# A change to a kernel

A Trainium2 kernel in raw Bass. Each change is traced through the code before it is run; then its result is given, and at the end why.

## The inputs

From the reference program:

~~~python
D_MODEL = 1024
BATCH = 1
SEQ = 256
DEPTH = 2
DEC_BATCH = 8
DEC_SEQ = 1
PAST_LEN = 2048
PAGE_SIZE = 128
N_EVEN = (DEPTH + 1) // 2
N_ODD = DEPTH // 2
ALPHA = (2 * DEPTH) ** 0.25
BETA = (8 * DEPTH) ** -0.25
LN_EPS = 1e-5
MIX_WIDTH = D_MODEL
A_HEADS = 4
A_DK = 128
A_DV = 128
A_WIDTH = A_HEADS * A_DV
A_CHUNK = 64
B_WIDTH = MIX_WIDTH - A_WIDTH
POOL_SIZES = (2, 4, 8, 16)
B_GROUPS = len(POOL_SIZES)
B_GW = B_WIDTH // B_GROUPS
POOL_CTX = max(POOL_SIZES) - 1
IN_A_WIDTH = 2 * A_HEADS * A_DK + 2 * A_WIDTH + B_WIDTH
C_HEADS = 16
C_KV_HEADS = 2
C_GROUP = C_HEADS // C_KV_HEADS
C_HD = 64
WINDOW = 128
C_SCALE = C_HD ** -0.5
IN_C_WIDTH = (C_HEADS + 2 * C_KV_HEADS) * C_HD
N_MEM = 256
M_HEADS = 4
M_HD = D_MODEL // M_HEADS
M_SCALE = M_HD ** -0.5
PEER_HEADS = 8
N_KEYS = 128
N_EXPERTS = N_KEYS * N_KEYS
PEER_DQ = 256
PEER_TOPK = 16
PEER_BLOCK = 128
kernel_name = 'hybrid_hgrn2_pool_swa_peer_step'
F32 = jnp.float32
~~~

The reference program's inputs, by name, type and shape:

~~~text
x_prompt: float32 [1, 256, 1024]
x_sample: float32 [8, 1, 1024]
mem_prompt: float32 [1, 256, 1024]
state_hgrn: float32 [1, 8, 4, 128, 128]
state_pool: float32 [1, 8, 15, 512]
cache_swa_k: float32 [1, 8, 128, 2, 64]
cache_swa_v: float32 [1, 8, 128, 2, 64]
cache_mem_k: float32 [2, 8, 256, 4, 256]
cache_mem_v: float32 [2, 8, 256, 4, 256]
w_in_a: float32 [1, 1024, 2560]
hgrn_gamma: float32 [2, 512]
hgrn_norm_g: float32 [1, 512]
pool_w: float32 [1, 4, 128, 128]
pool_scale: float32 [1, 512]
w_out_a: float32 [1, 1024, 1024]
w_in_c: float32 [1, 1024, 1280]
attn_sinks: float32 [1, 16]
w_out_c: float32 [1, 1024, 1024]
mem_wq: float32 [2, 1024, 1024]
mem_wkv: float32 [2, 1024, 2048]
mem_wo: float32 [2, 1024, 1024]
peer_wq: float32 [2, 1024, 2048]
peer_subkeys: float32 [2, 8, 2, 128, 128]
peer_u: float32 [2, 16384, 1024]
peer_v: float32 [2, 16384, 1024]
ln_g: float32 [2, 3, 1024]
ln_b: float32 [2, 3, 1024]
~~~

## The kernel

This version passes the check below. Parts that the changes do not touch are left out, as marked.

~~~python
from contextlib import ExitStack
import concourse.bass as bass
from concourse import mybir
F32 = mybir.dt.float32
F32R = mybir.dt.float32r
F16 = mybir.dt.float16
U32 = mybir.dt.uint32
ALU = mybir.AluOpType
ACT = mybir.ActivationFunctionType
AX = mybir.AxisListType.X
P = 128
D = 1024
DC = D // P
TP = 256
TS = 8
T = TP + TS
TX = T + 2
LAYERS = 2
# ... lines 19 to 22 left out
CHUNK = 64
LEVELS = tuple(1 << i for i in range(6))
# ... lines 25 to 28 left out
HD = 64
MH = 4
MHD = 256
NMEM = 256
PH = 8
TOPK = 16
NKEYS = 128
LOWEST = -3.0e38
SLOTS = 4
HC = DC // 2
# ... lines 39 to 46 left out
        step = Step(nc, io, top)
# ... lines 48 to 61 left out
class Step:
# ... lines 63 to 77 left out
        self.squares, self.slab_hi = self.pair("squares", [P, DC, T], "slab_hi", [P, 2, DC, P])
        self.ps = top.enter_context(nc.psum_tensor("banks", [P, 8, 512], F32))
        self.slab_ready = [nc.alloc_semaphore(f"slab_ready{s}") for s in range(SLOTS)]
        self.product_done = nc.alloc_semaphore("projection_product_done")
        self.slab_hi_ready = nc.alloc_semaphore("projection_slab_hi_ready")
        self.slab_lo_ready = [nc.alloc_semaphore(f"projection_slab_lo{g}_ready") for g in range(2)]
        self.half_product_done = nc.alloc_semaphore("projection_half_product_done")
# ... lines 85 to 88 left out
        self.v_split = nc.alloc_semaphore("v_half_slab_split")
# ... lines 90 to 100 left out
        for layer in range(LAYERS):
# ... lines 102 to 126 left out
    def sem(self, name):
        s = self.nc.alloc_semaphore(name)
        self.layer_sems.append(s)
        return s
    def link(self, engine, name, instruction, wait=True):
        sem = {"vector": self.vector_done, "scalar": self.scalar_done, "gpsimd": self.gpsimd_done}[name]
        self.count[name] += 1
        instruction.then_inc(sem, 1)
        if wait:
            engine.wait_ge(sem, self.count[name])
# ... lines 137 to 147 left out
    def load_until(self, sp, end):
        for n in range(self.loaded, min(end, len(self.slabs))):
            _, _, src, k = self.slabs[n]
            self.slot_free(sp, n)
            sp.dma_start(self.ring[:, n % SLOTS, :], src[k]).then_inc(self.slab_ready[n % SLOTS], 16)
        self.loaded = max(self.loaded, min(end, len(self.slabs)))
# ... lines 154 to 174 left out
    def load_values(self, sp, layer, b, part):
        sp.dma_start(self.cache[1][:, b], self.io["cache_v"][layer, b]).then_inc(self.values_loaded[part], 16)
# ... lines 177 to 180 left out
            def _(sp):
                sp.wait_ge(self.stored, 16 * self.stores)
# ... lines 183 to 192 stand in the diff
            else:
                act.wait_ge(step.product_done, step.product_count(n - 2))
        cs = slice(g * HC, (g + 1) * HC)
        nc.scalar.activation(step.slab_hi[:, (k + 1) % 2, cs], step.slab(n)[:, cs], ACT.Copy).then_inc(step.slab_hi_ready, 1)
def split_low(step, engine, n, halves):
    nc, k = step.nc, step.split_number[n]
    for g in halves:
        cs = slice(g * HC, (g + 1) * HC)
        engine.wait_ge(step.slab_hi_ready, 2 * k + g + 1)
        (nc.gpsimd if engine is nc.gpsimd else nc.vector).tensor_tensor(
            step.ring_lo[:, n % SLOTS, cs], step.slab(n)[:, cs], step.slab_hi[:, (k + 1) % 2, cs].bitcast(F32),
            ALU.subtract).then_inc(step.slab_lo_ready[g], 1)
def slabs_split(step, pool, n, halves=(0,)):
    for g in halves:
        pool.wait_ge(step.slab_lo_ready[g], step.split_number[n] + 1)
def product(step, pe, n, bank, s_part=None, operand=None, width=T, between=None, s_from=0, s_ahead=None):
    nc, k = step.nc, step.split_number[n]
    xh, xl = operand or step.operand
    wh, wl = step.slab_hi[:, (k + 1) % 2], step.ring_lo[:, n % SLOTS]
    out = step.ps[:, bank, 0:width]
    for c in range(DC):
        if c % HC == 0:
            pe.wait_ge(step.slab_lo_ready[c // HC], k + 1)
        if s_part is not None and c >= s_from:
            pe.wait_ge(s_part, c + 1 - s_from)
        if s_ahead is not None and c < s_from:
            pe.wait_ge(s_ahead, c + 1)
        nc.tensor.matmul(out, wh[:, c, :], xh[:, c, :], start=(c == 0), stop=False)
        nc.tensor.matmul(out, wh[:, c, :], xl[:, c, :], start=False, stop=False)
        last = nc.tensor.matmul(out, wl[:, c, :], xh[:, c, :], start=False, stop=(c == DC - 1))
        if c == HC - 1:
            last.then_inc(step.half_product_done, 1)
        if between is not None and c == between[0]:
            between[1]()
    last.then_inc(step.product_done, 1)
QUERY_BANKS = 6
MEAN_BANK, VAR_BANK = 6, 7
class Fold:
    def __init__(self, step, layer, which, count, room, split=0, chunks=0, operand=None, first_bank=3, mixed=(None, None)):
        self.operand, self.first_bank = operand or step.operand, first_bank
        self.mixed_written, self.ahead_split = mixed
        self.step, self.layer, self.which, self.count, self.split, self.chunks = step, layer, which, count, split, chunks
        self.base = step.used
        self.query = self.base + DC
        number_slabs(step, self.base, DC + count)
        self.tag = tag = f"{'mixer' if which == 0 else 'cross'}_{layer}"
        self.sub = layer * 3 + which
        part = lambda n, k: room[:, n * T:(n + k) * T]
        self.squares = part(0, DC).rearrange("p (c t) -> p c t", c=DC)
        self.total, self.square_sum, self.minus_mean = part(DC, 1), part(DC + 1, 1), part(DC + 2, 1)
        self.rstd_q = part(DC + 3, 1)
        self.columns = room[:, (DC + 4) * T:(DC + 4) * T + 2 * count].rearrange("p (k w) -> p k w", w=2)
        self.mixed_hi = step.sem(f"mixed_chunk_hi_ready_{tag}")
        self.mixed_lo = step.sem(f"mixed_chunk_split_{tag}")
        self.res = step.sem(f"residual_chunk_ready_{tag}")
        self.added = step.sem(f"residual_chunk_added_{tag}")
        self.scaled_hi = step.sem(f"scaled_chunk_hi_ready_{tag}")
        self.scaled_lo = step.sem(f"scaled_chunk_split_{tag}")
        self.mean = step.sem(f"mean_ready_{tag}")
        self.centred = step.sem(f"centred_chunk_ready_{tag}")
        self.squared = step.sem(f"squared_chunk_ready_{tag}")
        self.summed = step.sem(f"squares_added_{tag}")
        self.var = step.sem(f"variance_ready_{tag}")
        self.std = step.sem(f"deviation_ready_{tag}")
        self.rstd_ready = step.sem(f"reciprocal_ready_{tag}")
        self.cols = step.sem(f"query_scale_shift_columns_copied_{tag}")
        self.read = step.sem(f"query_chunk_read_{tag}")
        self.corrected = step.sem(f"query_chunk_corrected_{tag}")
        self.shifted = step.sem(f"query_chunk_shifted_{tag}")
# ... lines 262 to 267 left out
    def tensor(self, pe, late=None):
        step, nc = self.step, self.step.nc
        mean, var = step.ps[:, MEAN_BANK, 0:T], step.ps[:, VAR_BANK, 0:T]
# ... lines 271 to 276 left out
        for j in range(DC):
            if j >= 3:
                pe.wait_ge(self.res, j - 2)
            product(step, pe, self.base + j, j % 3, self.mixed_lo if j == 0 and self.chunks < DC else None, self.operand,
                    between=late if j == 0 else None, s_from=self.chunks, s_ahead=self.ahead_split if j == 0 else None)
# ... lines 282 to 294 left out
    def scalar(self, act, result, scale, after, before_last=None):
        step, nc = self.step, self.step.nc
# ... lines 297 to 351 left out
    def vector(self, dve, result, scale, after, ready=None):
        step, nc = self.step, self.step.nc
# ... lines 354 to 415 left out
        step, nc = self.step, self.step.nc
# ... lines 417 to 432 left out
    nc, io, ps = step.nc, step.io, step.ps
    L = f"_{layer}"
# ... lines 435 to 441 left out
    step.big = at("expert_activations", [P, NKEYS, T], 0)
# ... lines 443 to 453 left out
    xh, xl = step.operand
# ... lines 455 to 462 left out
        room = step.squares[:].rearrange("p c t -> p (c t)")[:, 0:2 * D]
# ... lines 464 to 753 left out
class MemoryProducts:
    def __init__(self, step, layer, base, mem, bank):
        self.step, self.base, self.mem, self.bank_of = step, base, mem, bank
        self.values_T = None
        self.read = step.sem(f"memory_chunk_copied{layer}")
        self.copied = step.sem(f"memory_value_chunk_copied{layer}")
        self.turned = step.sem(f"memory_value_chunk_transposed{layer}")
    def bank(self, k):
        return self.step.ps[:, self.bank_of + k % 2, :]
# ... lines 763 to 769 stand in the diff
        nc = self.step.nc
        pe.wait_ge(self.copied, k - DC + 1)
        for m in range(NMEM // P):
            last = nc.tensor.transpose(self.bank(k)[:, NMEM + m * P:NMEM + (m + 1) * P],
                                       self.values_T[:, k % 2, m * P:(m + 1) * P], self.step.ident)
        last.then_inc(self.turned, 1)
    def copy(self, act, k):
        step, nc = self.step, self.step.nc
        act.wait_ge(step.product_done, step.product_count(self.base + k))
        if k < DC:
            nc.scalar.activation(step.mem_k[:, k, :], self.bank(k)[:, 0:NMEM], ACT.Copy).then_inc(self.read, 1)
        else:
            nc.scalar.activation(self.values_T[:, k % 2, :], self.bank(k)[:, 0:NMEM], ACT.Copy).then_inc(self.copied, 1)
    def copy_transposed(self, act, k):
        if k < DC:
            return
        step, nc = self.step, self.step.nc
        act.wait_ge(self.turned, k - DC + 1)
        out = step.mem_v[:, :, (k - DC) * P:(k - DC + 1) * P]
        nc.scalar.activation(out, self.bank(k)[:, NMEM:2 * NMEM].rearrange("p (m f) -> p m f", m=NMEM // P),
                             ACT.Copy).then_inc(self.read, 1)
def hgrn_pool_mixer(step, layer):
    nc, io, ps = step.nc, step.io, step.ps
    H4 = HEADS_A
    NP, NS = H4 * TP, H4 * TS
    base = step.used
    with ExitStack() as ctx:
# ... lines 797 to 816 left out
        mem, mem_lo = step.pair("memory_T", [P, DC, NMEM], "memory_lo", [P, DC, NMEM], ctx)
# ... lines 818 to 823 left out
        NB = 3
# ... lines 825 to 841 left out
        def difference(dve, i):
            if i >= NB:
                dve.wait_ge(s_pd, 2 + i - NB + 1)
            half = LEVELS[i]
# ... lines 846 to 867 left out
        memory = MemoryProducts(step, layer, base + 20, (mem_hi, mem_lo), 4)
        memory.values_T = values_T
        with ExitStack() as c1, nc.Block("mixer_in", no_gpsimd_drain=True) as block:
# ... lines 871 to 878 left out
            x_split = step.sem("x_hi_ready")
            x_low = step.sem("x_lo_ready")
# ... lines 881 to 886 left out
            xh, xl = step.operand
            x_halves = [slice(g * HC, (g + 1) * HC) for g in range(2)]
            @block.sync
# ... lines 890 to 896 stand in the diff
                sp.dma_start(step.const[:], io["const"]).then_inc(step.constants_ready, 16)
                sp.dma_start(step.ln[:], io["ln"]).then_inc(step.constants_ready, 16)
                step.load_until(sp, base + 21 + SLOTS)
                sp.wait_ge(step.constants_ready, 32)
            @block.gpsimd
            def _(pool):
                late_loads = {1: (mem[:], io["mem"], mem_ready), 3: (smask[:], io["scan_mask"], late),
# ... lines 904 to 909 left out
                for j in range(22):
# ... lines 911 to 915 left out
                    if 0 <= c < DC:
                        pool.wait_ge(s_mh, c + 1)
                        nc.gpsimd.tensor_tensor(mem_lo[:, c], mem[:, c], mem_hi[:, c].bitcast(F32), ALU.subtract)
# ... lines 919 to 921 left out
            def _(pe):
# ... lines 923 to 944 stand in the diff
                        pe.wait_ge(s_use, j - 3)
                    elif j >= N_SIG + 4:
                        pe.wait_ge(s_cp, j - 3 - N_SIG)
                    product(step, pe, base + j, j % 4)
# ... lines 949 to 955 left out
                memory.product(pe, 0)
            @block.scalar
            def _(act):
# ... lines 959 to 966 stand in the diff
                        act.wait_ge(s_low, 1)
                        nc.scalar.activation(lbt[:, 1:3, :], lbt[:, 1:3, :], ACT.Exp).then_inc(s_lexp, 1)
                    c = j - MEM_HI
                    if 0 <= c < DC:
                        act.wait_ge(mem_ready, 16)
                        nc.scalar.activation(mem_hi[:, c], mem[:, c], ACT.Copy).then_inc(s_mh, 1)
                    act.wait_ge(step.product_done, step.product_count(base + j))
# ... lines 974 to 996 left out
            def _(dve):
                link = lambda ins, wait=True: step.link(dve, "vector", ins, wait)
# ... lines 999 to 1006 stand in the diff
                                        ALU.subtract).then_inc(s_low, 1)
                def lower_bound():
                    dve.wait_ge(s_lexp, 1)
                    link(nc.vector.tensor_tensor(lbt[:, 3, :], lbt[:, 1, :], lbt[:, 2, :], ALU.add))
                    link(nc.vector.reciprocal(lbt[:, 3, :], lbt[:, 3, :]))
                    link(nc.vector.tensor_tensor(lb, lbt[:, 1, :], lbt[:, 3, :], ALU.mult))
                    link(nc.vector.tensor_scalar(oml, lb, -1.0, 1.0, ALU.mult, ALU.add))
                def level_mask(i):
                    half = (LEVELS + (CHUNK,))[i]
                    halves = lambda ap: ap.rearrange("p (n two t) -> p n two t", two=2, t=half)
# ... lines 1017 to 1020 left out
                def decays(n):
                    if n == 0:
# ... lines 1023 to 1025 left out
                        nc.vector.tensor_scalar(kk[:], fg[:], -1.0, 1.0, ALU.mult, ALU.add).then_inc(s_kk, 1)
                        dve.wait_ge(s_ln, 1)
                    elif n <= H4:
                        cols = slice((n - 1) * TP, n * TP)
                        nc.vector.tensor_tensor_scan(cum[:, cols], smask[:], lf[:, cols], 0.0, ALU.mult, ALU.add).then_inc(s_b, 1)
                    elif n == H4 + 1:
                        dve.wait_ge(s_b, H4)
                        chunks = lambda ap: ap[:, 0:NP].rearrange("p (n t) -> p n t", t=CHUNK)
# ... lines 1034 to 1066 left out
        base = step.used
        with ExitStack() as c1, nc.Block("mixer_attention", no_gpsimd_drain=True) as block:
            NL = len(LEVELS)
            att, part = lf[:, 0:NP], out_h[:, 0:NP]
# ... lines 1071 to 1073 left out
            sums = sb("sample_window_sums", [P, H4, TS], c1)
# ... lines 1075 to 1123 left out
            def _(sp):
                for k in range(2 * DC):
# ... lines 1126 to 1130 left out
                    if k < DC:
                        sp.wait_ge(memory.read, k + 1)
# ... lines 1133 to 1139 left out
                sp.wait_ge(memory.read, 2 * DC)
                step.store(sp, io["mem_v_out"][layer], step.mem_v[:])
            @block.tensor
# ... lines 1143 to 1149 stand in the diff
                    if k:
                        pe.wait_ge(s_kv, k)
# ... lines 1152 to 1244 left out
                memory_pair(15)
                memory.transpose(pe, 2 * DC - 1)
# ... lines 1247 to 1255 stand in the diff
                                         scale=psc[:, g:g + 1]).then_inc(s_pc, 1)
                act.wait_ge(s_rT, 1)
# ... lines 1258 to 1300 left out
            def _(pool):
# ... lines 1302 to 1322 left out
                for g in range(H4):
                    low(7 + g, (0, 1))
                    shift = 1 << g
# ... lines 1326 to 1431 left out
def window_mixer(step, layer, block):
    nc, io, ps = step.nc, step.io, step.ps
    base = step.used
    with ExitStack() as ctx:
# ... lines 1436 to 1444 left out
        mem, mem_lo = step.pair("memory_T1", [P, DC, NMEM], "memory_lo1", [P, DC, NMEM], ctx)
# ... lines 1446 to 1503 left out
        base = step.used
        with ExitStack() as c1:
            NB = 3
# ... lines 1507 to 1583 left out
            def _(pe):
# ... lines 1585 to 1618 left out
                def sample(h):
                    if h in SAMPLE_AT:
                        pe.wait_ge(s_oc, h - 2)
                    if h == SAMPLE_AT[0]:
# ... lines 1623 to 1625 left out
                        each_pair(own_q, kx, between).then_inc(s_ss, 1)
                    elif h == SAMPLE_AT[1]:
                        pe.wait_ge(s_sp, 1)
                        nc.tensor.transpose(between, ss[:], step.ident).then_inc(s_spt, 1)
                    elif h == SAMPLE_AT[2]:
                        pe.wait_ge(s_spc, 1)
                        pe.wait_ge(s_vrow, 16)
                        each_pair(own_p, vx, between).then_inc(s_so, 1)
                    elif h == SAMPLE_AT[3]:
                        pe.wait_ge(s_sor, 1)
                        nc.tensor.transpose(between, rows_o[:], step.ident).then_inc(s_soT, 1)
# ... lines 1637 to 1644 left out
                    last.then_inc(s_vT, 1)
                pe.wait_ge(s_ml, 4)
# ... lines 1647 to 1654 stand in the diff
                    if h in SAMPLE_AT:
                        pe.wait_ge((s_se, s_spc, s_sor, s_sx)[SAMPLE_AT.index(h)], 1)
                    if h:
                        values(h - 1)
                memory.transpose(pe, 2 * DC - 1)
                values(HEADS_C - 1)
            @block.vector
            def _(dve):
                link = lambda ins, wait=True: step.link(dve, "vector", ins, wait)
                dve.wait_ge(late, 32)
                link(nc.vector.tensor_scalar(nsnk[:], snk[:], -1.0, None, ALU.mult))
                def head_scores(h):
# ... lines 1667 to 1670 left out
                    nc.vector.tensor_tensor(sc[:, b, :], ps[:, h % 2, 0:3 * P], step.masks, ALU.add).then_inc(s_mk, 1)
# ... lines 1672 to 1726 left out
            def _(act):
# ... lines 1728 to 1741 left out
                def sample(h):
# ... lines 1743 to 1746 left out
                    elif h == SAMPLE_AT[1]:
# ... lines 1748 to 1750 left out
                        nc.scalar.activation(own, between.rearrange("p (a w r) -> p a w r", w=4, r=8), ACT.Copy).then_inc(s_spc, 1)
                    elif h == SAMPLE_AT[2]:
                        act.wait_ge(s_so, 1)
                        nc.scalar.activation(rows_o[:], between, ACT.Copy).then_inc(s_sor, 1)
                def chunk_high(c):
                    act.wait_ge(s_sx, 1)
                    act.wait_ge(s_oc, 2 * c + 2)
                    nc.scalar.activation(xh[:, c, :], step.mixed[:, c, :], ACT.Copy).then_inc(s_xc, 1)
                for h in range(HEADS_C):
# ... lines 1760 to 1765 left out
                            nc.scalar.activation(vs[:, kv, :], ps[0:TS, 4 + kv, TP:TP + P], ACT.Copy).then_inc(s_vc, 1)
# ... lines 1767 to 1776 stand in the diff
                    elif h == HEADS_C - 1:
                        for c in range(CHUNKS_AHEAD // 2, CHUNKS_AHEAD):
                            chunk_high(c)
                memory.copy_transposed(act, 2 * DC - 1)
# ... lines 1781 to 1784 left out
    nc, io, ps = step.nc, step.io, step.ps
    L = f"_{layer}"
# ... lines 1787 to 1801 left out
        over, step.layer_sems = step.layer_sems, []
        peer_down(step, layer, block, big, rows, gates, ahead, read, gated, over)
PLAIN = 48
GROUP = 4
# ... lines 1806 to 1814 left out
def peer_up(step, layer, block, big, qT, scratch, query_part, row_index, row_gate, ahead):
    nc, io, ps = step.nc, step.io, step.ps
    L = f"_{layer}"
    base = step.used
# ... lines 1819 to 1821 left out
    xh, xl = step.operand
# ... lines 1823 to 1830 left out
    NB = 3
# ... lines 1832 to 1835 left out
    with ExitStack() as c1:
# ... lines 1837 to 1847 left out
        cols = late[:, 0:NB * GROUP * P // 2].bitcast(F16).rearrange("p (b k n) -> p b k n", b=NB, k=GROUP)
# ... lines 1849 to 1867 left out
        wh, wl = ahead[0:2]
# ... lines 1869 to 1985 left out
            def high(i, s, g):
                if g == 0:
                    act.wait_ge(step.slab_ready[s], ready(i))
                act.wait_ge(step.u_product, half_done(SLOTS * i + s - 2, g))
                buf = (2 * s + g) % 4
                nc.scalar.activation(hi[:, buf], step.slab(s)[:, g * HC:(g + 1) * HC, :], ACT.Copy).then_inc(s_hi, 1)
# ... lines 1992 to 2048 left out
        def _(dve):
# ... lines 2050 to 2178 left out
            for n in range(PLAIN, NKEYS):
# ... lines 2180 to 2190 left out
                if n == NKEYS - 2:
                    dve.wait_ge(s_wh, 1)
                    nc.vector.tensor_tensor(wl[:], big[:, 0, 0:TP], wh[:].bitcast(F32), ALU.subtract)
                    for g in range(2):
                        dve.wait_ge(s_vh, g + 1)
                        nc.vector.tensor_tensor(first_v_lo[:, chunks_of(g), :], step.slab(v_slot)[:, chunks_of(g), :],
                                                hi[:, g].bitcast(F32), ALU.subtract).then_inc(step.v_split, 1)
    step.used += NKEYS
    return s_g, s_wm
# ... lines 2200 to 2213 stand in the diff
    assert not in_pair(n)
    return n - sum(in_pair(m) for m in range(n))
def buffer_of(k):
    return k % 2 if k < WHOLE_FROM else (2 - (k - WHOLE_FROM)) % 3
# ... lines 2218 to 2224 left out
def peer_down(step, layer, block, big, row_index, row_gate, ahead, s_read, s_gated, over):
    nc, io, ps = step.nc, step.io, step.ps
    L = f"_{layer}"
    base = step.used
    vb = step.slabs[base][1]
    HALF = D // 2
    NG = TOPK // 2
    NB = 4
    room = step.squares[:].rearrange("p c t -> p (c t)")
    dense = room[:, 0:NKEYS * TS]
    own = room[:, 1536:1536 + NG * 32].rearrange("p (j n) -> p j n", n=32)
    hidden = room[:, 1808:1808 + NG]
    token_of = room[:, 1816:1816 + TS]
    group_of = room[:, 1824:1824 + TS]
    small = lambda t: (room[:, 2048 + 20 * t:2060 + 20 * t], room[:, 2060 + 20 * t:2062 + 20 * t],
                       room[:, 2062 + 20 * t:2063 + 20 * t], room[:, 2063 + 20 * t:2064 + 20 * t])
    flat = big[:].rearrange("p n t -> p (n t)")
# ... lines 2242 to 2248 stand in the diff
        first_hi = ahead[2][:, 0:2].rearrange("p b c m -> p (b c m)")
        first_lo = ahead[3][:].rearrange("p c m -> p (c m)")
        w_at = (nc.sbuf_base + 31) // 32 * 32
        wh = step.sb("w_hi" + L, [P, 2, TP], F32R, ctx=c1)
        wl = step.sb("w_lo" + L, [P, 2, TP], F32R, ctx=c1)
        v_at = step.operand_at + (w_at - step.operand_at) % SAME_PLACE
        assert v_at + 2 * 4 * HALF * 4 <= step.operand_end
        hi, lo = (nc.alloc_sbuf_tensor_at(f"v_{name}" + L, [P, 4, HALF], F32R, offset=v_at + k * 4 * HALF * 4)
# ... lines 2257 to 2262 left out
        v_hi_of = lambda k: third_hi[:] if buffer_of(k) == 2 else hi[:, 2 * buffer_of(k):2 * buffer_of(k) + 2, :]
        v_lo_of = lambda k: third_lo[:] if buffer_of(k) == 2 else lo[:, 2 * buffer_of(k):2 * buffer_of(k) + 2, :]
        w_hi_of = lambda k: ahead[0][:] if buffer_of(k) == 2 else wh[:, buffer_of(k), :]
        w_lo_of = lambda k: ahead[1][:] if buffer_of(k) == 2 else wl[:, buffer_of(k), :]
# ... lines 2267 to 2294 left out
        s_wl = step.sem("w_lo_ready" + L)
# ... lines 2296 to 2303 left out
        s_own = step.sem("own_columns_ready" + L)
# ... lines 2305 to 2310 stand in the diff
        s_var = step.sem("decoded_variance_ready" + L)
# ... lines 2312 to 2316 left out
        def _(sp):
            def refill(n):
                k = single(n)
                sp.wait_ge(step.v_split, 2 * (vb + k + 1 - SLOTS))
                sp.dma_start(step.ring[:, k % SLOTS, :], io["v"][layer * P + n]).then_inc(step.slab_ready[k % SLOTS], 16)
            def pair_load(pair):
# ... lines 2323 to 2326 left out
                else:
                    sp.wait_ge(s_wl, PASSED - 1)
# ... lines 2329 to 2369 left out
        def _(act):
            def high(n):
                step.wait_slab(act, base + n)
                for g in range(2):
                    if n >= 2:
                        act.wait_ge(s_y, 2 * n + g - 3)
                    if g:
                        nc.scalar.activation(w_hi_of(n), big[:, n, 0:TP], ACT.Copy).then_inc(s_wh, 1)
                    nc.scalar.activation(v_hi_of(n)[:, g, :], step.ring[:, n % SLOTS, g * HALF:(g + 1) * HALF],
                                         ACT.Copy).then_inc(s_hi, 1)
# ... lines 2380 to 2411 left out
            for n in range(1, MIXED_FROM):
# ... lines 2413 to 2421 left out
                if n == SUM_FROM:
                    act.wait_ge(s_val, NG // NB)
# ... lines 2424 to 2430 stand in the diff
                        nc.scalar.activation(z[t][:, g * HALF:(g + 1) * HALF], ps[0:b - a, 5, :], ACT.Copy,
                                             scale=ALPHA).then_inc(s_xc, 1)
                if n == DECODED_STD_AT:
                    act.wait_ge(s_var, 1)
                    stats, mv, std, shift = small(2)
                    nc.scalar.activation(std[0:TS], mv[0:TS, 1:2], ACT.Sqrt, bias=step.eps[0:TS]).then_inc(s_std, 1)
            act.wait_ge(s_ys, 1)
            act.wait_ge(s_wl, PASSED - 1)
# ... lines 2439 to 2457 left out
        def _(dve):
# ... lines 2459 to 2478 left out
            def sums_of_two(pair):
# ... lines 2480 to 2482 left out
                halves = pair_v[:].rearrange("p s (g f) -> p (s g) f", g=2)
# ... lines 2484 to 2510 left out
            for n in range(1, MIXED_FROM):
# ... lines 2512 to 2519 left out
                if n == OWN_AT:
# ... lines 2521 to 2523 left out
                    dve.wait_ge(s_gate, 1)
# ... lines 2525 to 2541 stand in the diff
                    nc.vector.tensor_scalar(z[2], z[2], mv[:, 0:1], std, ALU.subtract, ALU.mult).then_inc(norm.decoded, 1)
            two, more = slice(0, 2), slice(2, 4)
            for pair in range(PAIRS):
                n, m = MIXED_FROM + CYCLE * pair, PAIRS_FROM + CYCLE * pair
                whole_low(n)
                pair_v_low(pair, slice(4, 5), pair_v[:, 0, 0:HALF], 1)
# ... lines 2548 to 2559 left out
            def join():
# ... lines 2561 to 2563 left out
                def add(out, a, b, op, after=0):
# ... lines 2565 to 2587 left out
        def _(pe):
            def down(n):
# ... lines 2590 to 2592 left out
                for g in range(2):
                    pe.wait_ge(step.v_split, 2 * (vb + k) + g + 1)
                    if first:
                        pe.wait_ge(s_read, NKEYS - 1 + g)
                        pe.wait_ge(s_gated, NKEYS - 1 + g - FIRST_GATED)
                        half = slice(g * HALF, (g + 1) * HALF)
# ... lines 2599 to 2601 left out
                    for t in range(2):
                        bank, ts = ps[:, 2 * t + g, :], slice(t * P, (t + 1) * P)
# ... lines 2604 to 2607 left out
            def down_pair(pair):
                w_split = {"a11": 1, "a12": 2, "a22": 2, "s1": 3, "s2": 3, "s3": 3, "s4": 3}
                v_split = {"b11": 1, "b21": 2, "b22": 2, "t1": 4, "t3": 4, "t2": 3, "t4": 3}
# ... lines 2611 to 2627 left out
            def add_groups():
# ... lines 2629 to 2632 left out
                last.then_inc(s_ys, 1)
            def token_transposes(r):
                t, g, a, b = token_round(r)
                if r:
                    pe.wait_ge(s_xc, r)
                for k in range(HC):
                    last = nc.tensor.transpose(ps[0:b - a, 5, k * P:(k + 1) * P], step.x[:, g * HC + k, a:b], step.ident)
                last.then_inc(s_xt, 1)
            for n in range(PAIRS_FROM):
                down(n)
                if n in VALUES_AT:
                    values(VALUES_AT.index(n))
                if n == SUM_FROM + 1:
# ... lines 2646 to 2679 stand in the diff
        self.halves = [slice(g * HALF, (g + 1) * HALF) for g in range(2)]
# ... lines 2681 to 2687 stand in the diff
        self.std = step.sem("token_deviation_ready" + L)
        self.shift = step.sem("token_shift_ready" + L)
        self.normed_a = step.sem("token_half_normed_scalar" + L)
        self.normed_v = step.sem("token_half_normed_vector" + L)
        self.turned = step.sem("normed_chunk_transposed" + L)
        self.xv = step.sem("x_chunk_ready_vector" + L)
        self.xa = step.sem("x_chunk_ready_scalar" + L)
        self.hi_a = step.sem("x_chunk_hi_ready_scalar" + L)
        self.hi_v = step.sem("x_chunk_hi_ready_vector" + L)
        self.lo_p = step.sem("x_chunk_lo_ready_gpsimd" + L)
        self.lo_v = step.sem("x_chunk_lo_ready_vector" + L)
# ... lines 2699 to 2704 left out
    def sync(self, sp):
        step = self.step
        if self.next_slab is None:
# ... lines 2708 to 2711 left out
    def vector(self, dve):
# ... lines 2713 to 2740 stand in the diff
                                ALU.mult).then_inc(self.normed_v, 1)
        def low(c):
            dve.wait_ge(self.hi_a, c + 1)
            nc.vector.tensor_tensor(xl[:, 2 * c + 1, :], step.x[:, 2 * c + 1, :], xh[:, 2 * c + 1, :].bitcast(F32),
                                    ALU.subtract).then_inc(self.lo_v, 1)
        for c in range(DC // 2):
            j = 2 * c + 1
            dve.wait_ge(self.turned, j + 1)
            nc.vector.tensor_scalar(step.x[:, j, :], self.bank(j), self.g(j), self.b(j), ALU.mult, ALU.add).then_inc(self.xv, 1)
            if self.next_slab is not None:
                dve.wait_ge(self.xa, c + 1)
                nc.vector.tensor_copy(xh[:, 2 * c, :], step.x[:, 2 * c, :]).then_inc(self.hi_v, 1)
# ... lines 2753 to 2756 left out
    def tensor(self, pe):
        step, nc, z = self.step, self.step.nc, self.z
# ... lines 2759 to 2766 left out
        low_half, high_half = range(HC), range(HC, DC)
        pe.wait_ge(self.decoded, 1)
        decoded(low_half)
        for r in range(KEEP_BUSY):
# ... lines 2771 to 2777 stand in the diff
        pe.wait_ge(self.normed_v, 1)
        turn(1, low_half)
        pe.wait_ge(self.normed_a, 3)
        turn(1, high_half)
        if self.next_slab is None:
            return
        n = self.next_slab
        k = step.split_number[n]
        xh, xl = step.operand
        wh, wl = step.slab_hi[:, (k + 1) % 2], step.ring_lo[:, n % SLOTS]
        out = step.ps[:, self.FIRST_BANK, 0:T]
        for g in range(2):
            pe.wait_ge(step.slab_lo_ready[g], k + 1)
# ... lines 2791 to 2799 left out
    def scalar(self, act):
        step, nc, z = self.step, self.step.nc, self.z
        xh, xl = step.operand
        def deviation(t):
            stats, mv, std, shift = self.small(t)
            act.wait_ge(self.var, t + 1)
            nc.scalar.activation(std, mv[:, 1:2], ACT.Sqrt, bias=step.eps).then_inc(self.std, 1)
        def normed(t, halves):
            stats, mv, std, shift = self.small(t)
            act.wait_ge(self.shift, t + 1)
            for g in halves:
                half = z[t][:, self.halves[g]]
# ... lines 2812 to 2827 left out
    def gpsimd(self, pool, passed):
        step, nc = self.step, self.step.nc
        xh, xl = step.operand
# ... lines 2831 to 2872 left out
def kernel(**inputs):
# ... lines 2874 to 2896 left out
    part = [w[:, i * 512:(i + 1) * 512] for i in (0, 1, 3, 2, 4)]
    first = (part, [wc[:, :nq]] + dup)
    outs = (a["w_out_a"][0], a["w_out_c"][0])
    cols = []
    for layer in range(LAYERS):
# ... lines 2902 to 2919 left out
    io = {k: nc.dram_tensor(f"in_{k}", v.shape, F32, kind="ExternalInput").ap() for k, v in arrays.items()}
    for k, shape in _OUTS.items():
        io[k] = nc.dram_tensor(f"out_{k}", shape, F32, kind="ExternalOutput").ap()
# ... lines 2923 to 2940 left out
~~~

## The check

Each version is built for the chip and then run in the instruction-level simulator with its race detector on. The run must end, and the outputs must be finite and agree with the reference within bounds. A version can fail by a data race, a semaphore race, a deadlock, NaN or inf, wrong values, a read of memory that it has not written, or a refusal by the build. The simulator fills memory that was never written with NaN and refuses most reads of bytes that still belong to an earlier tile.

## Change 1, to the kernel above

~~~diff
--- before.py
+++ after.py
@@ -183,10 +183,10 @@
 def number_slabs(step, first, count):
     for n in range(first, first + count):
         step.split_number.setdefault(n, len(step.split_number))
-def split_high(step, act, n):
+def split_high(step, act, n, halves=range(2)):
     nc, k = step.nc, step.split_number[n]
     step.wait_slab(act, n)
-    for g in range(2):
+    for g in halves:
         if n - 2 in step.split_number:
             if g == 0:
                 act.wait_ge(step.half_product_done, step.split_number[n - 2] + 1)
@@ -763,7 +763,8 @@
     def product(self, pe, k):
         if k >= 2:
             pe.wait_ge(self.read, k - 1)
-        product(self.step, pe, self.base + k, self.bank_of + k % 2, None, self.mem, NMEM)
+        product(self.step, pe, self.base + k, self.bank_of + k % 2, None, self.mem, NMEM,
+                between=(HC, lambda: self.transpose(pe, k - 1)))
     def transpose(self, pe, k):
         if k < DC:
             return
@@ -890,7 +891,7 @@
             def _(sp):
                 for g, cs in enumerate(x_halves):
                     sp.dma_start(step.x[:, cs], io["x"][:, cs]).then_inc(x_ready[g], 16)
-                step.load_until(sp, base + 2)
+                    step.load_until(sp, base + g + 1)
                 for dst, name in ((gam, "gamma"), (ng, "norm_g"), (psc, "pool_scale")):
                     sp.dma_start(dst[:], io[name]).then_inc(params, 16)
                 step.load_until(sp, base + SLOTS)
@@ -923,22 +924,27 @@
                 def first_product():
                     wh, wl = step.slab_hi[:, 1], step.ring_lo[:, base % SLOTS]
                     out = ps[:, 0, 0:T]
-                    for c in range(DC):
-                        if c % HC == 0:
-                            pe.wait_ge(x_split, c // HC + 1)
-                            pe.wait_ge(step.slab_hi_ready, c // HC + 1)
-                        nc.tensor.matmul(out, wh[:, c, :], xh[:, c, :], start=(c == 0), stop=False)
-                    for c in range(DC):
-                        if c % HC == 0:
-                            pe.wait_ge(x_low, c // HC + 1)
-                        nc.tensor.matmul(out, wh[:, c, :], xl[:, c, :], start=False, stop=False)
-                    for c in range(DC):
-                        if c % HC == 0:
-                            pe.wait_ge(step.slab_lo_ready[c // HC], 1)
-                        last = nc.tensor.matmul(out, wl[:, c, :], xh[:, c, :], start=False, stop=(c == DC - 1))
-                        if c == HC - 1:
-                            last.then_inc(step.half_product_done, 1)
-                    last.then_inc(step.product_done, 1)
+                    chunks = [range(g * HC, (g + 1) * HC) for g in range(2)]
+                    def high(g):
+                        pe.wait_ge(x_split, g + 1)
+                        pe.wait_ge(step.slab_hi_ready, g + 1)
+                        for c in chunks[g]:
+                            nc.tensor.matmul(out, wh[:, c, :], xh[:, c, :], start=(c == 0), stop=False)
+                    def low_activations(g):
+                        pe.wait_ge(x_low, g + 1)
+                        for c in chunks[g]:
+                            nc.tensor.matmul(out, wh[:, c, :], xl[:, c, :], start=False, stop=False)
+                    def low_weights(g):
+                        pe.wait_ge(step.slab_lo_ready[g], 1)
+                        for c in chunks[g]:
+                            last = nc.tensor.matmul(out, wl[:, c, :], xh[:, c, :], start=False, stop=(c == DC - 1))
+                        return last
+                    high(0)
+                    low_activations(0)
+                    high(1)
+                    low_weights(0).then_inc(step.half_product_done, 1)
+                    low_activations(1)
+                    low_weights(1).then_inc(step.product_done, 1)
                 first_product()
                 for j in range(1, 20):
                     if 4 <= j < N_SIG + 4:
@@ -959,8 +965,7 @@
                 for g, cs in enumerate(x_halves):
                     act.wait_ge(x_ready[g], 16)
                     nc.scalar.activation(xh[:, cs], step.x[:, cs], ACT.Copy).then_inc(x_split, 1)
-                split_high(step, act, base)
-                split_high(step, act, base + 1)
+                    split_high(step, act, base + g)
                 for j, what in enumerate(order):
                     split_high(step, act, base + j + 2)
                     if j == 0:
@@ -999,8 +1004,7 @@
                 for g, cs in enumerate(x_halves):
                     dve.wait_ge(x_split, g + 1)
                     nc.vector.tensor_tensor(xl[:, cs], step.x[:, cs], xh[:, cs].bitcast(F32), ALU.subtract).then_inc(x_low, 1)
-                split_low(step, dve, base, (1,))
-                split_low(step, dve, base + 1, (1,))
+                    split_low(step, dve, base + g, (1,))
                 dve.wait_ge(params, 48)
                 link(nc.vector.tensor_tensor(lbt[:, 0, :], gam[:, 0, :], gam[:, 1, :], ALU.max))
                 nc.vector.tensor_tensor(lbt[:, 1:3, :], gam[:], lbt[:, 0:1, :].to_broadcast([P, 2, H4]),
@@ -1143,7 +1147,6 @@
             def _(pe):
                 def memory_pair(k):
                     memory.product(pe, k)
-                    memory.transpose(pe, k - 1)
                 def outer(k):
                     pe.wait_ge(s_row, 1)
                     pe.wait_ge(s_dg, k // 4 + 1)
@@ -1247,9 +1250,10 @@
             @block.scalar
             def _(act):
                 def high_and_copy(k):
-                    split_high(step, act, base + k + 2)
+                    split_high(step, act, base + k + 2, (0,))
+                    memory.copy_transposed(act, k - 1)
                     memory.copy(act, k)
-                    memory.copy_transposed(act, k - 1)
+                    split_high(step, act, base + k + 2, (1,))
                 def pool_copy(g):
                     act.wait_ge(s_py, g + 1)
                     nc.scalar.activation(step.mixed[:, H4 + g, :], ps[:, 6, 0:T], ACT.Copy,
@@ -1647,8 +1651,6 @@
                 for h in range(HEADS_C):
                     sample(h)
                     memory.product(pe, h)
-                    if h:
-                        memory.transpose(pe, h - 1)
                     if h + 2 < HEADS_C:
                         scores(h + 2)
                     transposes(h)
@@ -1767,10 +1769,11 @@
                     if h:
                         head_copy(h - 1)
                     sample(h)
-                    split_high(step, act, base + h + 2)
-                    memory.copy(act, h)
+                    split_high(step, act, base + h + 2, (0,))
                     if h:
                         memory.copy_transposed(act, h - 1)
+                    memory.copy(act, h)
+                    split_high(step, act, base + h + 2, (1,))
                     if h == HEADS_C - 2:
                         for c in range(CHUNKS_AHEAD // 2):
                             chunk_high(c)
@@ -2200,14 +2203,14 @@
 FIRST_GATED = next(n for n in range(NKEYS) if groups_before(n))
 SAME_PLACE = 512
 OWN_AT, VALUES_AT, SUM_FROM = 10, (12, 18), 22
-DECODED_STD_AT, DECODED_NORM_AT = 30, 31
+DECODED_ADD_AT, DECODED_STATS_AT, DECODED_STD_AT, DECODED_NORM_AT = 29, 31, 34, 35
 CYCLE = 6
 PAIRS_FROM, PAIRS_END = 40, 124
 PAIRS = (PAIRS_END - PAIRS_FROM) // CYCLE
 SINGLES = NKEYS - 2 * PAIRS
 MIXED_FROM = PAIRS_FROM - CYCLE + 2
 JOINED_AT = PAIRS_END - CYCLE + 4
-WHOLE_FROM = 27
+WHOLE_FROM = 28
 def in_pair(n):
     return PAIRS_FROM <= n < PAIRS_END and (n - PAIRS_FROM) % CYCLE < 2
 def single(n):
@@ -2242,7 +2245,8 @@
     z = [flat[:, 0:D], flat[:, D:2 * D], flat[0:TS, 2 * D:3 * D]]
     FREED = -(-3 * D // T)
     TOKENS_AT = (13, 16, 19, 21, 23, 25)
-    norm = TokenNorm(step, layer, z, small, base + SINGLES if layer + 1 < LAYERS else None)
+    norm = TokenNorm(step, layer, z, small, base + SINGLES if layer + 1 < LAYERS else None,
+                     lambda t: room[:, 24 * t:24 * t + 24])
     with ExitStack() as c1:
         got_at = (nc.sbuf_base + 31) // 32 * 32
         got = step.sb("gathered_rows" + L, [P, NB, D], ctx=c1)
@@ -2305,6 +2309,7 @@
         s_val = step.sem("decoded_values_added" + L)
         s_part = step.sem("decoded_parts_copied" + L)
         s_ys = step.sem("decoded_output_ready" + L)
+        s_ya = step.sem("decoded_output_added" + L)
         s_xt = step.sem("x_tokens_transposed" + L)
         s_xc = step.sem("x_tokens_copied" + L)
         s_std = step.sem("decoded_deviation_ready" + L)
@@ -2424,7 +2429,7 @@
                     for g in range(2):
                         nc.scalar.activation(got[:, 0, g * HALF:(g + 1) * HALF], ps[:, 6 + g, :], ACT.Copy).then_inc(s_part, 1)
                 for r in range(6):
-                    if n == TOKENS_AT[r] + 1:
+                    if n == TOKENS_AT[r] + 2:
                         t, g, a, b = token_round(r)
                         act.wait_ge(s_xt, r + 1)
                         act.wait_ge(s_wl, FREED - 1)
@@ -2525,17 +2530,21 @@
                     dve.wait_ge(s_zero, 1)
                     nc.vector.tensor_tensor(own[:, :, 0:TS], hidden.unsqueeze(2).to_broadcast([P, NG, TS]),
                                             token_of.unsqueeze(1).to_broadcast([P, NG, TS]), ALU.mult).then_inc(s_own, 1)
-                if n == SUM_FROM + 5:
-                    dve.wait_ge(s_xc, 6)
-                    dve.wait_ge(s_ys, 1)
-                    link = lambda ins: step.link(dve, "vector", ins)
-                    stats, mv, std, shift = (part[0:TS] for part in small(2))
-                    for g in range(2):
-                        half = z[2][:, g * HALF:(g + 1) * HALF]
-                        link(nc.vector.tensor_tensor(half, half, ps[0:TS, (4, 6)[g], :], ALU.add))
-                        last = nc.vector.bn_stats(stats[:, 6 * g:6 * g + 6], half)
-                    link(last)
-                    nc.vector.bn_aggr(mv, stats).then_inc(s_var, 1)
+                link = lambda ins: step.link(dve, "vector", ins)
+                stats, mv, std, shift = (part[0:TS] for part in small(2))
+                decoded_half = lambda g: z[2][:, g * HALF:(g + 1) * HALF]
+                for g in range(2):
+                    if n == DECODED_ADD_AT + g:
+                        dve.wait_ge(s_xc, 6)
+                        dve.wait_ge(s_ys, 1)
+                        nc.vector.tensor_tensor(decoded_half(g), decoded_half(g), ps[0:TS, (4, 6)[g], :],
+                                                ALU.add).then_inc(s_ya, 1)
+                    if n == DECODED_STATS_AT + g:
+                        dve.wait_ge(s_ya, g + 1)
+                        last = nc.vector.bn_stats(stats[:, 6 * g:6 * g + 6], decoded_half(g))
+                        if g:
+                            link(last)
+                            nc.vector.bn_aggr(mv, stats).then_inc(s_var, 1)
                 if n == DECODED_NORM_AT:
                     dve.wait_ge(s_std, 1)
                     link(nc.vector.reciprocal(std, std))
@@ -2646,34 +2655,36 @@
                     add_groups()
                 if n in TOKENS_AT:
                     token_transposes(TOKENS_AT.index(n))
-            pe.wait_ge(s_var, 1)
+            pe.wait_ge(s_ya, 2)
             for pair in range(PAIRS):
                 down_pair(pair)
                 for j in range(2, CYCLE):
                     down(PAIRS_FROM + CYCLE * pair + j)
             for n in range(PAIRS_END, NKEYS - 2):
                 down(n)
-            for t in range(2):
+            for t, g, cols in norm.LAST_PIECES:
                 for n in (NKEYS - 2, NKEYS - 1):
                     k = single(n)
-                    if t == 0:
+                    if t == 0 and g == 0:
                         pe.wait_ge(s_wl, k)
                         pe.wait_ge(step.v_split, 2 * (vb + k + 1))
-                    for g in range(2):
-                        bank, ts = ps[:, 2 * t + g, :], slice(t * P, (t + 1) * P)
-                        nc.tensor.matmul(bank, w_hi_of(k)[:, ts], v_hi_of(k)[:, g, :], start=False, stop=False)
-                        nc.tensor.matmul(bank, w_lo_of(k)[:, ts], v_hi_of(k)[:, g, :], start=False, stop=False)
-                        last = nc.tensor.matmul(bank, w_hi_of(k)[:, ts], v_lo_of(k)[:, g, :], start=False,
-                                                stop=(n == NKEYS - 1))
-                        if n == NKEYS - 1:
-                            last.then_inc(norm.tile_done, 1)
+                    bank, ts = ps[:, 2 * t + g, cols], slice(t * P, (t + 1) * P)
+                    nc.tensor.matmul(bank, w_hi_of(k)[:, ts], v_hi_of(k)[:, g, cols], start=False, stop=False)
+                    nc.tensor.matmul(bank, w_lo_of(k)[:, ts], v_hi_of(k)[:, g, cols], start=False, stop=False)
+                    last = nc.tensor.matmul(bank, w_hi_of(k)[:, ts], v_lo_of(k)[:, g, cols], start=False,
+                                            stop=(n == NKEYS - 1))
+                last.then_inc(norm.piece_done, 1)
             norm.tensor(pe)
     step.used += SINGLES
 KEEP_BUSY = 14
 TOKEN_TILES = ((0, P), (P, TP), (TP, T))
 class TokenNorm:
     FIRST_BANK = 4
-    def __init__(self, step, layer, z, small, next_slab):
+    LAST_PIECES = ((0, 0, slice(0, 512)), (0, 1, slice(0, 512)), (1, 0, slice(0, 512)), (1, 1, slice(0, 256)),
+                   (1, 1, slice(256, 512)))
+    PIECE = 256
+    def __init__(self, step, layer, z, small, next_slab, piece_stats):
+        self.piece_stats = piece_stats
         self.step, self.layer, self.z, self.small, self.next_slab = step, layer, z, small, next_slab
         self.sub = layer * 3 + 2
         HALF = D // 2
@@ -2681,7 +2692,7 @@
         L = f"_{layer}"
         if next_slab is not None:
             number_slabs(step, next_slab, 2)
-        self.tile_done = step.sem("down_tile_half_ready" + L)
+        self.piece_done = step.sem("down_piece_ready" + L)
         self.decoded = step.sem("decoded_output_normed" + L)
         self.sums = step.sem("residual_half_ready" + L)
         self.var = step.sem("token_variance_ready" + L)
@@ -2713,28 +2724,38 @@
         step, nc, z = self.step, self.step.nc, self.z
         xh, xl = step.operand
         link = lambda ins: step.link(dve, "vector", ins)
-        def residual(t):
-            for g in range(2):
-                dve.wait_ge(self.tile_done, 2 * t + g + 1)
-                half = z[t][:, self.halves[g]]
-                nc.vector.tensor_tensor(half, half, step.ps[:, 2 * t + g, :], ALU.add).then_inc(self.sums, 1)
-        def moments(t):
-            stats, mv, std, shift = self.small(t)
-            for g in range(2):
-                dve.wait_ge(self.sums, 2 * t + g + 1)
-                last = nc.vector.bn_stats(stats[:, 6 * g:6 * g + 6], z[t][:, self.halves[g]])
+        HALF = D // 2
+        def residual(k):
+            t, g, cols = self.LAST_PIECES[k]
+            dve.wait_ge(self.piece_done, k + 1)
+            part = z[t][:, self.halves[g]][:, cols]
+            nc.vector.tensor_tensor(part, part, step.ps[:, 2 * t + g, cols], ALU.add).then_inc(self.sums, 1)
+        def statistics(k):
+            t, g, cols = self.LAST_PIECES[k]
+            dve.wait_ge(self.sums, k + 1)
+            for a in range(cols.start, cols.stop, self.PIECE):
+                j = (HALF * g + a) // self.PIECE
+                last = nc.vector.bn_stats(self.piece_stats(t)[:, 6 * j:6 * j + 6], z[t][:, HALF * g + a:HALF * g + a + self.PIECE])
+            return last
+        def moments(t, last):
             link(last)
-            nc.vector.bn_aggr(mv, stats).then_inc(self.var, 1)
+            nc.vector.bn_aggr(self.small(t)[1], self.piece_stats(t)).then_inc(self.var, 1)
         def scale_and_shift(t):
             stats, mv, std, shift = self.small(t)
             dve.wait_ge(self.std, t + 1)
             link(nc.vector.reciprocal(std, std))
             nc.vector.tensor_scalar(shift, mv[:, 0:1], std, -1.0, ALU.mult, ALU.mult).then_inc(self.shift, 1)
         residual(0)
-        moments(0)
+        statistics(0)
         residual(1)
+        moments(0, statistics(1))
+        residual(2)
+        statistics(2)
         scale_and_shift(0)
-        moments(1)
+        residual(3)
+        statistics(3)
+        residual(4)
+        moments(1, statistics(4))
         scale_and_shift(1)
         stats, mv, std, shift = self.small(1)
         nc.vector.tensor_scalar(z[1][:, self.halves[0]], z[1][:, self.halves[0]], mv[:, 0:1], std, ALU.subtract,
@@ -2771,7 +2792,7 @@
             nc.tensor.transpose(step.ps[:, self.FIRST_BANK, 512 - P:512], step.ident, step.ident)
         pe.wait_ge(self.normed_a, 1)
         turn(0, low_half)
-        pe.wait_ge(self.sums, 4)
+        pe.wait_ge(self.sums, len(self.LAST_PIECES))
         decoded(high_half)
         pe.wait_ge(self.normed_a, 2)
         turn(0, high_half)
~~~

### Trace

1. Hunks in order.
- `split_high` gains `halves`; `slab_hi`, `slab_hi_ready`.
- `MemoryProducts.product` issues `transpose(pe, k - 1)` at chunk `HC`; banks `bank_of + k % 2`, `copied`, `turned`.
- mixer_in sync, PE, scalar, vector: loads and splits interleaved per half; `first_product` reordered, bank 0.
- Both attention blocks: the separate transpose is removed; the scalar order becomes half 0, `copy_transposed(k-1)`, `copy(k)`, half 1; `values_T`, `read`.
- Constants `DECODED_*` and `WHOLE_FROM = 28`; new semaphore `s_ya`; token copies at `TOKENS_AT[r] + 2`.
- Decoded add and statistics are spread over n = 29 to 32; PE waits `s_ya >= 2`; banks 4 and 6.
- The tail loop runs over `LAST_PIECES`; `piece_done`; banks 0 to 3, bank 3 in two column halves.
- `TokenNorm.vector` works per piece; `piece_stats` is `room[:, 0:48]`; the `sums` wait becomes 5.

2. mixer_in. Does the interleave stall or change counts? `split_high(base)` gives `slab_hi_ready` 1 and 2, and `split_high(base + 1)` gives 3 and 4, as before. `split_low(base, (1,))` waits for 2·0+1+1 = 2 and `split_low(base + 1, (1,))` for 4. Neither waits on PE, provided `n - 2` is not in `split_number` for the first two slabs, as before. `high(g)` waits `x_split` and `slab_hi_ready` g+1. `half_product_done` rides on the last matmul of `low_weights(0)`. The Trainium skill, "PSUM — Partial Sum Buffer", states that matmuls complete in program order, so `high(0)` and `low_activations(0)`, the readers of `wh[:, 0:4]`, are finished by then. `wh[:, 4:8]` is released by `product_done`. `start=(c == 0)` stays on the first matmul. The split counts match.

3. Transpose inside the product. Does it disturb the open group? Product k accumulates in bank `k % 2`, and `transpose(k-1)` writes columns 256:512 of the other bank, so the open group's bits are untouched. At k = 0, `transpose(-1)` returns on `k < DC`. At k = 9, c = 4, PE waits `copied >= 1`, which `copy(8)` gives after `product_done` of product 8. Product 9's chunk 4 needs `slab_lo_ready[1]` of slab 9, whose high half is split in `high_and_copy(7)`. Its half 1 waits `product_done` of product 7, already past. There is no cycle.

4. Scalar order at k = 9: half 0 of slab 11 waits `half_product_done` of product 9 (c = 3); `copy_transposed(8)` waits `turned >= 1` (c = 4); `copy(9)` waits for the end of product 9. This follows PE's order. `read` counts 8 after the key chunks and 9 after `copy_transposed(8)`. Product 10 waits `read >= 9` before it reuses bank(8). `values_T[:, 1]` is rewritten by `copy(11)` after `copy_transposed(10)` waited `turned >= 3`, which covers the read by `transpose(9)`. The last trip keeps `memory.transpose(pe, 2 * DC - 1)`, and `read` reaches 16. In the window mixer, `vs` is read from `ps[0:TS, 4 + kv, TP:TP + P]`; the lines that order it against the earlier transposes are left out.

5. `WHOLE_FROM = 28`. `MIXED_FROM` = 40−6+2 = 36, `PAIRS` = 14, `SINGLES` = 100. `buffer_of(28)` = 2, then 1, 0. k = 29 takes buffer 1, last used by k = 27, a distance of two. With 27, k = 28 took buffer 1 and k = 29 took buffer 0. The lines for the third buffer and for `whole_low` are left out, so this is not decided.

6. Token rounds. The scalar copy of round r moves to n = 15, 18, 21, 23, 25, 27, and PE transposes at 13, 16, 19, 21, 23, 25. After `down(21)`, PE waits `s_xc >= 3`, given in scalar trip n = 21. Of PE, `high(21)` waits only for `s_y >= 40`, from `down(19)`. If the trip calls `high(n)`, or `high(n+1)` needing `down(20)`, the copy is reached without `down(22)`. The call itself is left out; no cycle shows in the printed lines.

7. Decoded path. The adds at n = 29 and 30 wait `s_xc >= 6` and `s_ys`. The statistics at 31 and 32 wait `s_ya` 1 and 2, which closes the same-engine read after write. `link(last)` precedes `bn_aggr`; 34 and 35 are below 36, so both trips exist. PE's `s_ya >= 2` covers both PSUM reads of banks 4 and 6. At g = 1, `last` is bound in the same trip. This part closes.

8. Tail loop. Pieces increment `piece_done` to 1 (bank 0), 2 (bank 1), 3 (bank 2), 4 (bank 3, columns 0:256) and 5 (bank 3, columns 256:512). The waits sit in piece 0, and `v_split >= 2 * (vb + k + 1)` covers both halves for each n. The first three pieces are whole banks, complete before they are read.

9. Does piece 3's reader meet piece 4's writer? `residual(3)` runs `dve.wait_ge(self.piece_done, 4)` and then reads `step.ps[:, 3, 0:256]` on 128 partitions. After `last.then_inc(norm.piece_done, 1)` for piece 3, PE goes straight to piece 4. The only waits in the loop are under `if t == 0 and g == 0`, so six matmuls into `ps[:, 3, 256:512]` follow with no wait on `sums`. The vector instructions ahead of `residual(3)` wait on `sums >= 3` and `std >= 1`, neither of which follows piece 4. The Trainium skill, "PSUM — Partial Sum Buffer", states that two engines on one bank and quadrant collide even at disjoint columns, and that guards go by bank and quadrant, not by address. No semaphore orders this VectorE read against those TensorE writes in either direction. In practice the `std` round trip may delay the read past piece 4, but that is timing, not an order. The old code read bank 3 only after `tile_done >= 4`, its final write. This is an unordered bank conflict.

10. A second place in bank 3: piece 3's last matmul carries `stop=True`, and piece 4 then continues with `start=False`. The same page says the last flag has no effect on the written-bits, so the sums are right; the Trainium skill does not say how the builder treats it.

11. `piece_stats` overlaps `dense = room[:, 0:1024]`. Indices j run 0 to 3, giving columns 24t to 24t+24, all written before `bn_aggr`, with `link(last)` between. The users of `dense` are left out; the first write follows `piece_done >= 1`, at the end of PE's stream. `sums >= 5` before `decoded(high_half)` counts all five adds. Four equal groups of 256 give the same moments.

12. Weighing. Steps 2 to 4, 6, 7 and 11 close on printed lines, apart from the left-out parts noted there; step 5 stays open. Step 9 lacks an order on every schedule, and it is met at the end of layer 0's `peer_down`. The forecast is a data race in PSUM bank 3 between `residual(3)` and piece 4's matmuls. The remaining doubt is whether the detector tracks banks or only bytes.

Verdict before the run: it fails with a data race (chance of passing: 17 in 100).

### Result

The version failed with a data race.

~~~text
RaceCondition: Single-core race (core 0)
WRITE(squares) without proper synchronization with prior op READ(slab_hi_52) which is Pool instruction #438, but this WRITE is only synchronized with Pool instructions through #431.
Prior Instruction I-11129 :  PL TensorTensor wait:S[projection_slab_hi_ready]>=155 out=[dt.float32r@slab_ring_lo_49_set+1024:[[4096, 128], [1, 512]]] in=[dt.float32@slab_ring_set+1024:[[4096, 128], [1, 512]], dt.float32@slab_hi_52_set:[[2048, 128], [1, 512]]] op=AluOpType.subtract  update:S[projection_slab_lo0_ready]++1
Current Instruction I-12785 : DVE BNStats wait:S[residual_half_ready_0]>=1 out=[dt.float32@squares_set:[[2112, 128], [1, 6]]] in=[dt.float32@expert_activations_0_2295_set:[[33792, 128], [1, 256]]] 
~~~

## Trying a fix

The `BNStats` of `statistics(0)` writes columns 0:6 of `squares`. Its space is paired with `slab_hi`, whose two buffers span columns 0:2048. The Pool subtract I-11129 waits `slab_hi_ready >= 155` = 2·77+0+1, so it reads half 0 of split 77, in buffer (77+1)%2 = 0, columns 0:512. Pool instruction #438 is not covered; DVE knows only #431. Split 77 is likely the second slab that `number_slabs(step, next_slab, 2)` prepares for layer 1, so its high part must outlive this block and a wait alone would let statistics overwrite it. The line at fault is `lambda t: room[:, 24 * t:24 * t + 24]`; the old statistics began at column 2048. A repair must keep them in 2048:2112. Both tiles can share 24 columns, because `bn_aggr` of tile 0 precedes `residual(2)`, on which `statistics(2)` waits.

~~~diff
--- before.py
+++ after.py
@@ -2240,6 +2240,6 @@
     token_of = room[:, 1816:1816 + TS]
     group_of = room[:, 1824:1824 + TS]
-    small = lambda t: (room[:, 2048 + 20 * t:2060 + 20 * t], room[:, 2060 + 20 * t:2062 + 20 * t],
-                       room[:, 2062 + 20 * t:2063 + 20 * t], room[:, 2063 + 20 * t:2064 + 20 * t])
+    small = lambda t: (room[:, 2072:2084], room[:, 2084 + 4 * t:2086 + 4 * t],
+                       room[:, 2086 + 4 * t:2087 + 4 * t], room[:, 2087 + 4 * t:2088 + 4 * t])
     flat = big[:].rearrange("p n t -> p (n t)")
     z = [flat[:, 0:D], flat[:, D:2 * D], flat[0:TS, 2 * D:3 * D]]
@@ -2247,5 +2247,5 @@
     TOKENS_AT = (13, 16, 19, 21, 23, 25)
     norm = TokenNorm(step, layer, z, small, base + SINGLES if layer + 1 < LAYERS else None,
-                     lambda t: room[:, 24 * t:24 * t + 24])
+                     lambda t: room[:, 2048:2072])
     with ExitStack() as c1:
         got_at = (nc.sbuf_base + 31) // 32 * 32
~~~

Piece statistics take 2048:2072, the decoded statistics 2072:2084, and the three sets of mean, variance, deviation and shift end at 2096, inside the old footprint and clear of `slab_hi`. The wait `sums >= 3` orders the reuse by tile 1. A left-out user of `small(t)[0]` for tiles 0 or 1 would be a risk. The bank 3 overlap of step 9 remains and may show now if the detector goes by bank; a pass is still more likely. Chance of passing: 77 in 100.

The patched version stopped with an error in the simulator.

~~~text
RuntimeError: I-14894: start=False matmul into banks outside an open accumulation group in that PSUM bank (none started, already stopped, or the data belongs to another group): missing start=True?
~~~

### A second try, on top of the first

The race on `squares` is gone; a fault that it hid now shows. I-14894 is a `start=False` matmul into `banks` without an open group. This is step 10's place: `LAST_PIECES` cuts bank 3 into columns 0:256 and 256:512. At `n == NKEYS - 1` the first cut carries `stop=True` and ends the bank's group; the second cut then continues with `start=False`. Moving the flag alone would leave `residual(3)` reading bank 3 beside piece 4's writes, the unordered conflict of step 9, since the Trainium skill, "PSUM — Partial Sum Buffer", has guards go by bank and quadrant. So TensorE must finish each bank whole, with one stop, before VectorE reads it. The adds and statistics can stay in pieces, with `residual` waiting for its bank's count, `2 * t + g + 1`, instead of `k + 1`.

~~~diff
--- before.py
+++ after.py
@@ -2663,5 +2663,6 @@
             for n in range(PAIRS_END, NKEYS - 2):
                 down(n)
-            for t, g, cols in norm.LAST_PIECES:
+            for t, g in ((0, 0), (0, 1), (1, 0), (1, 1)):
+                cols = slice(0, HALF)
                 for n in (NKEYS - 2, NKEYS - 1):
                     k = single(n)
@@ -2728,5 +2729,5 @@
         def residual(k):
             t, g, cols = self.LAST_PIECES[k]
-            dve.wait_ge(self.piece_done, k + 1)
+            dve.wait_ge(self.piece_done, 2 * t + g + 1)
             part = z[t][:, self.halves[g]][:, cols]
             nc.vector.tensor_tensor(part, part, step.ps[:, 2 * t + g, cols], ALU.add).then_inc(self.sums, 1)
~~~

TensorE now ends four whole-bank groups, as before the change, and `piece_done` reaches 4. Residuals 0 to 4 wait for 1, 2, 3, 4 and 4, so no wait is out of reach and bank 3 is read only after its last write. VectorE still gives five `sums`, which the wait before `decoded(high_half)` counts. The risk is a left-out line that waits on `piece_done` for 5, or another hidden fault; a pass is likely. Chance of passing: 87 in 100.

The patched version passed the check.

The run confirms the two patches together; neither the chip nor each hunk alone was tried. They cure both faults and give up TensorE's column split of bank 3 and the early add there. "must keep them in 2048:2112" is too strong: any free space would do. So is "must finish each bank whole": one stop on the last cut plus a later read may also do. Split 77's later use was a guess.

## Why change 1 failed

The wait on `sums` in `statistics(0)` counts VectorE's first add, which itself follows only TensorE's first piece. That gives no order after Pool instruction #438: the first message shows order only through #431. Before the change the statistics lay at 2048 + 20t onward, past the 2·8·128 = 2048 columns of `slab_hi`.

The second fault has its own rule, from the simulator's message: in the simulator, a `start=False` matmul issued as these are needs an open accumulation group in its bank. The old code gave each bank one whole-bank stop, on its last matmul.

On a chip (not run) the engines are ordered only by semaphores (Trainium skill, "Trainium Architecture — The Big Picture"). Statistics could overwrite high weights before the subtract reads them.

The trace in hindsight. The outcome was reached by a wrong cause. Step 9 decided the forecast, on the bank 3 conflict between `residual(3)` and piece 4. The first message reports an SBUF race at `statistics(0)`, which VectorE issues earlier. The bank 3 conflict holds by the PSUM page but no run shows it; the patched version removes it by waiting for the bank's count.

Step 12 is false in "2 to 4, 6, 7 and 11 close on printed lines": step 11 does not close. It tested columns 0:48 only against `dense` and missed the printed `self.pair("squares", ..., "slab_hi", ...)`.

Step 10 pointed at the right place for the second fault and left the outcome open; the simulator refused the matmul.

Steps 4, 5, 6 and 11 rested on left-out lines. No run settles step 12's doubt about banks against bytes.

To carry over. When a change carves new scratch out of a shared buffer, list every name allocated over the same bytes, compute the column ranges, and find the wait that orders the new write after each other engine's use of the alias. When it cuts a PSUM bank into pieces, put the one stop on the last matmul of the group in that bank, let each other engine's read of the group come after that matmul, and order the read by semaphore against every TensorE write to the same bank and quadrant, at other columns too.
